# A change to a kernel

A Trainium2 kernel in Tile. Each change is traced through the code before it is run; then its result is given, and at the end why.

## The inputs

From the reference program:

~~~python
D_MODEL = 1024
BATCH = 1
SEQ = 512
DEPTH = 2
HEAD_DIM = 64
GRID_W = 64
Q_BLOCK = 128
ROPE_THETA = 10000.0
NORM_EPS = 1e-6
NEG_INF = -1e30
NUM_BUCKETS = 32
REL_MAX_DISTANCE = 1024
MLA_HEADS = 4
MLA_NOPE_DIM = 64
MLA_ROPE_DIM = 32
MLA_QK_DIM = MLA_NOPE_DIM + MLA_ROPE_DIM
MLA_V_DIM = 64
MLA_Q_RANK = 256
MLA_KV_RANK = 128
DIL_HEADS = 4
DIL_PATTERNS = ((128, 1), (512, 4), (2048, 16))
DIL_BLOCK = max(w // (2 * d) for w, d in DIL_PATTERNS)
GQA_HEADS = 4
GQA_KV_HEADS = 2
GQA_GROUP = GQA_HEADS // GQA_KV_HEADS
AXIAL_DIM = HEAD_DIM // 2
DIFF_HEADS = 4
DIFF_QK_DIM = HEAD_DIM // 2
DIFF_V_DIM = HEAD_DIM
NUM_BIAS_HEADS = DIL_HEADS + DIFF_HEADS
D_MIX = MLA_HEADS * MLA_V_DIM + DIL_HEADS * HEAD_DIM + GQA_HEADS * HEAD_DIM + DIFF_HEADS * DIFF_V_DIM
IN_COLS = sum(IN_SIZES)
N_GROUPS = 4
EXPERTS_PER_GROUP = 4
N_EXPERTS = N_GROUPS * EXPERTS_PER_GROUP
TOP_K = 2
D_FF_EXPERT = 512
kernel_name = 'hybrid_parallel_head_encoder'
~~~

The reference program's inputs, by name, type and shape:

~~~text
x: float32 [1, 512, 1024]
rel_bias: float32 [32, 8]
norm1_g: float32 [2, 1024]
w_in: float32 [2, 1024, 2464]
mla_q_norm_g: float32 [2, 256]
mla_kv_norm_g: float32 [2, 128]
mla_w_uq: float32 [2, 256, 384]
mla_w_ukv: float32 [2, 128, 512]
mla_qk_g: float32 [2, 2, 96]
dil_qk_g: float32 [2, 2, 64]
gqa_qk_g: float32 [2, 2, 64]
diff_qk_g: float32 [2, 2, 32]
diff_lambda: float32 [2, 4, 32]
diff_subln_g: float32 [2, 64]
mix_beta: float32 [2, 1024]
w_out: float32 [2, 1024, 1024]
norm2_g: float32 [2, 1024]
router_group_w: float32 [2, 1024, 4]
router_group_b: float32 [2, 4]
router_expert_w: float32 [2, 1024, 16]
router_expert_b: float32 [2, 16]
expert_w_gate: float32 [2, 16, 1024, 512]
expert_w_up: float32 [2, 16, 1024, 512]
expert_w_down: float32 [2, 16, 512, 1024]
~~~

## The kernel

This version passes the check below. Parts that the changes do not touch are left out, as marked.

~~~python
import math
from contextlib import ExitStack
import numpy as np
import concourse.bass as bass
import concourse.tile as tile
from concourse import mybir
from concourse._compat import with_exitstack
FT = mybir.dt.float32
FR = mybir.dt.float32r
BF = mybir.dt.bfloat16
I32 = mybir.dt.int32
AF = mybir.ActivationFunctionType
OP = mybir.AluOpType
AX = mybir.AxisListType
S = 512
D = 1024
NT = 4
EPS = 1e-6
NE = 16
# ... lines 20 to 31 stand in the diff
@with_exitstack
def hybrid_encoder(ctx: ExitStack, tc: tile.TileContext, I: dict, out: bass.AP, depth=2, dbg=None):
    nc = tc.nc
    V, A, G, PE, SP = nc.vector, nc.scalar, nc.gpsimd, nc.tensor, nc.sync
    cst = ctx.enter_context(tc.tile_pool(name="cst", bufs=1))
    wp = ctx.enter_context(tc.tile_pool(name="wp", bufs=4))
    drm = ctx.enter_context(tc.tile_pool(name="drm", bufs=1, space=bass.MemoryType.DRAM))
    ps = ctx.enter_context(tc.tile_pool(name="ps", bufs=2, space=bass.MemoryType.PSUM))
    ctx.enter_context(tc.manual_schedule())
    x_sb = cst.tile([128, NT, D], FT, name="x_sb")
# ... lines 42 to 45 left out
    iota = cst.tile([128, CAP], FT, name="iota")
    desc = cst.tile([128, 4], FT, name="desc")
    tokf = cst.tile([128, NT + 1], FT, name="tokf")
    tokb = cst.tile([128, NT, 2], BF, name="tokb")
# ... lines 50 to 58 left out
    def bias_steps(pq):
        with tc.tile_pool(name="bias", bufs=1, side="right", reuse_waits="tile") as bp:
# ... lines 61 to 68 left out
                    oh = bp.tile([32, 256], FT, name="oh")
# ... lines 70 to 83 left out
    def rstd(pool, ss, n, inv, name, E=V):
        x = "" if E is V else "g"
        v = pool.tile([128, n], FT, name=name + "v", tag="rsv" + x, bufs=1)
        y = pool.tile([128, n], FT, name=name + "y", tag=name + "y")
        f = pool.tile([128, n], FT, name=name + "f", tag="rsf" + x, bufs=1)
        ti = pool.tile([128, n], I32, name=name + "i", tag="rsi" + x, bufs=1)
        V.tensor_scalar(v, ss, inv, EPS, op0=OP.mult, op1=OP.add)
        V.tensor_scalar(ti, v.bitcast(I32), 1, None, op0=OP.logical_shift_right)
        V.tensor_scalar(y.bitcast(I32), ti, -1, 0x5f3759df, op0=OP.mult, op1=OP.add)
        for _ in range(3):
            if E is V:
                V.scalar_tensor_tensor(f, v, -0.5, y, op0=OP.mult, op1=OP.mult)
                V.tensor_tensor(f, f, y, op=OP.mult)
                V.scalar_tensor_tensor(y, f, 1.5, y, op0=OP.add, op1=OP.mult)
            else:
                E.tensor_tensor(f, y, y, op=OP.mult)
                E.tensor_tensor(f, f, v, op=OP.mult)
                E.tensor_scalar(f, f, -0.5, 1.5, op0=OP.mult, op1=OP.add)
                E.tensor_tensor(y, y, f, op=OP.mult)
        return y
    def split(hi, lo, src, E=V):
        A.activation(hi, src, AF.Copy)
        E.tensor_tensor(lo, src, hi.bitcast(FT), op=OP.subtract)
    class Weights:
        RAW, HL = 3, 6
        def __init__(self):
# ... lines 110 to 129 stand in the diff
                    r = pool.tile([128, 1024], FT, name="raw", bufs=bufs)[:, :k * n]
                elif self.spare and u < self.spare_upto:
                    self.where[u] = r = self.spare.pop(0)
# ... lines 133 to 139 stand in the diff
            while self.done < min(upto, self.loaded) and self.done < self.used + self.HL - self.held:
                u = self.done
                src, k, n, moe = self.spec[u]
                hi = wp.tile([128, 1024], FR, name="hi", bufs=self.HL)[:, :k * n]
                lo = wp.tile([128, 1024], FR, name="lo", bufs=self.HL)[:, :k * n]
                split(hi, lo, self.raw.pop(u), E)
                r = self.where.pop(u)
                if isinstance(r, bass.AP):
                    self.spare.append(r)
                self.hl[u] = (hi.rearrange("p (k n) -> p k n", k=k), lo.rearrange("p (k n) -> p k n", k=k))
                self.done += 1
                self.load(len(self.spec))
# ... lines 152 to 154 left out
        def room(self, n):
            self.held += n
            return [tuple(wp.tile([128, 1024], FR, name=nm, bufs=self.HL) for nm in ("hi", "lo")) for _ in range(n)]
        def free(self, upto):
            for u in range(self.used, upto):
# ... lines 160 to 165 stand in the diff
        us = [W.add(wv[:, k0:k0 + per, c:c + n], per, n, moe)
              for c in range(c0, c0 + parts * n, n) for k0 in range(0, kc, per)]
        wbase[key] = (us, per, n)
    def rows(key):
        us, per, n = wbase[key]
        return [(W.get(u)[0][:, j], W.get(u)[1][:, j]) for u in us for j in range(per)]
    MOE_ORDER = [(e, m) for i in range(NE + 1)
# ... lines 173 to 192 left out
    def mm3(pt, lhs, ws, first=True, last=True):
        n, tot = 0, 3 * len(ws)
        for (lh, ll), (wh, wl) in zip(lhs, ws):
            for a, b in ((lh, wh), (lh, wl), (ll, wh)):
                PE.matmul(pt, a, b, start=first and n == 0, stop=last and n == tot - 1)
                n += 1
    def turn(srcs, tag="tr"):
        pt = ps.tile([128, 512], FT, name="ptr", tag=tag)
        for i, s in enumerate(srcs):
            c = s.shape[-1]
            PE.transpose(pt[:c, i * 128:(i + 1) * 128], s, ident)
        return pt
    LATER = 100.0
    def warm(n):
        if n:
            pw = ps.tile([128, 512], FT, name="pw", tag="mm")
            for _ in range(n):
                PE.matmul(pw[:, :256], tri[:, 0], tri.rearrange("p a b -> p (a b)"), start=True, stop=True)
    class Filler:
        def __init__(self):
            self.q = []
        def add(self, gen):
            self.q.append(gen)
        def pump(self, budget):
            while self.q and budget > 0:
                try:
                    step = next(self.q[0])
                    budget -= 100 if step == 'turn' else step
                except StopIteration:
                    self.q.pop(0)
        def flush_but(self):
            while self.q:
                try:
                    if next(self.q[0]) == 'turn' and len(self.q) == 1:
                        break
                except StopIteration:
                    self.q.pop(0)
        def flush(self):
            self.pump(1e9)
    F = Filler()
    finish_x = None
    h2d = drm.tile([S, D], FT, name="h2d")
    xd = drm.tile([S, D], FT, name="xd")
    posd = drm.tile([2, S, NE], FT, name="posd")
    for layer in range(depth):
        last = layer == depth - 1
        dest = out.rearrange("b t d -> (b t) d") if last else xd
        stream = dest.rearrange("(t p) d -> p t d", p=128)
        lam_init = 0.8 - 0.6 * math.exp(-0.3 * layer)
        lg = cst.tile([128, NT, 20], FT, name="lg")
        moe_units = [u for e, m in MOE_ORDER for u in wbase[layer, e, m][0]]
        cm, cs = ExitStack(), ExitStack()
        with ExitStack() as c2:
            pq = c2.enter_context(tc.tile_pool(name=f"pq{layer}", bufs=1, space=bass.MemoryType.PSUM, reuse_waits="tile"))
# ... lines 247 to 264 stand in the diff
                    gt = gains[nm] = ap_.tile([128, n], FT, name=nm)
                    G.dma_start(gt, _bcast(I[nm][layer]))
                for nm, n in (('mla_qk_g', 96), ('dil_qk_g', 64), ('gqa_qk_g', 64), ('diff_qk_g', 32)):
                    gt = gains[nm] = ap_.tile([128, 2, n], FT, name=nm)
# ... lines 269 to 282 left out
                lt = sm.tile([128, 512], FT, name="sq", bufs=1)[:, :64].rearrange("p (a b) -> p a b", a=2)
# ... lines 284 to 297 left out
                    sq = sm.tile([128, 512], FT, name="sq", bufs=1)
# ... lines 299 to 319 left out
                h = ap_.tile([128, S], FR, name="qkh", bufs=5)
                l = ap_.tile([128, S], FR, name="qkl", bufs=5)
# ... lines 322 to 324 left out
            ring = {}
            def stacked(nm, j):
                if not ring:
                    a, b = ap_.tile([128, 3, S], FR, name="rq", tag="qm"), ap_.tile([128, 3, S], FR, name="rk", tag="km")
                    c, d = (ap_.tile([128, 2, S], FR, name=f"r{i}", tag=i) for i in ("vm", "v1"))
                    ring['qk'] = [c[:, 0], c[:, 1], a[:, 0], a[:, 1], a[:, 2], b[:, 0], d[:, 0], d[:, 1]]
# ... lines 331 to 337 stand in the diff
                def lower():
                    V.tensor_tensor(st[:, :, at:at + 32], src, st[:, :, :32].bitcast(FT), op=OP.subtract)
                def turned():
                    pt = turn([st[:, t].bitcast(FT) for t in range(NT)], "mm")
# ... lines 342 to 344 left out
            QK, TP = {}, {}
# ... lines 346 to 378 left out
            with ExitStack() as c3:
                hp = c3.enter_context(tc.tile_pool(name=f"hp{layer}", bufs=1, side="right", reuse_waits="tile"))
# ... lines 381 to 398 left out
                ss = sm.tile([128, NT], FT, name="ss1")
                rs, hs = {}, {}
                def square(t):
                    j = sm.tile([128, 512], FT, name="sq", bufs=1)
# ... lines 403 to 416 left out
                    pm = ps.tile([128, 512], FT, name="pm", tag="mm")[:, :n]
# ... lines 418 to 439 left out
                            sq = sm.tile([128, 512], FT, name="sq", bufs=1)
# ... lines 441 to 456 left out
                    pm = ps.tile([128, 512], FT, name="pm", tag="mm")
                    mm3(pm[:, :384], [(cT[c][0][:, ts_], cT[c][1][:, ts_]) for c in range(2)], rows((layer, 'uq')))
                    A.activation(qm[:, t].rearrange("p h d -> p (h d)"), pm[:, :384], AF.Copy)
                    pm = ps.tile([128, 512], FT, name="pm", tag="mm")
# ... lines 461 to 578 left out
                for _ in side:
                    pass
                del TP['hp']
            with ExitStack() as c3:
# ... lines 583 to 588 stand in the diff
                    Y[mi] = bp_.tile([128, NT, 256], FT, name="y", bufs=2)
                late = dict(wr=bp_.tile([128, 8, 20], FT, name="wr"), brg=bp_.tile([128, 28], FT, name="br"))
                late['beta'] = bp_.tile([128, D], FT, name="beta")
                new_m(0)
# ... lines 593 to 605 left out
                def beta_steps():
# ... lines 607 to 610 left out
                    yield 0
                class Unit:
                    def __init__(self, t, heads, v, bias, st):
                        self.t, self.heads, self.v, self.bias, self.st = t, heads, v, bias, st
# ... lines 615 to 621 stand in the diff
                            sc = pq.tile([128, S], FT, name="sc", tag="sc", bufs=3)
                            ts_ = slice(t * 128, (t + 1) * 128)
                            if len(qt) == 2:
                                PE.matmul(sc, qt[c][:, ts_], kt[c], start=True, stop=True)
# ... lines 626 to 660 left out
                    def turn(self):
                        pt = turn([self.p[:, k * 128:(k + 1) * 128] for k in range(NT)])
                        self.pT = tp.tile([128, S], FT, name="pT", bufs=2)
                        if self.t in (PTV if len(self.es) == 2 else (1, 3)):
                            V.tensor_copy(self.pT, pt)
                        else:
                            A.activation(self.pT, pt, AF.Copy)
                    def values(self):
# ... lines 669 to 677 stand in the diff
                    def head_out(self):
# ... lines 679 to 684 stand in the diff
                    split(mh[:, c], ml[:, c], pt)
                def finish(mi):
                    y, sl = Y[mi], slice(mi * 256, (mi + 1) * 256)
                    ss_ = sm.tile([128, NT], FT, name="yss")
                    if mi == 2:
                        for t in range(NT):
# ... lines 691 to 699 stand in the diff
                            G.tensor_tensor(sq, y[:, t:t + 2], y[:, t:t + 2], op=OP.mult)
                            yield LATER
                            V.tensor_reduce(ss_[:, t:t + 2], sq, axis=AX.X, op=OP.add)
                        r = rstd(sm, ss_, NT, 1.0 / 256, "yr", G)
# ... lines 704 to 706 left out
                            G.tensor_tensor(y[:, t], y[:, t], late['beta'][:, sl], op=OP.mult)
                            yield LATER
                    if mi:
                        new_m(mi)
                    for c in range(2):
                        yield LATER
# ... lines 713 to 743 stand in the diff
                             for mi in mis for c in range(2)], rows((layer, 'out', mis[0], n)))
                    xs = x_sb[:, t, n * 512:(n + 1) * 512]
                    V.tensor_tensor(xs, xs, pm, op=OP.add)
                def outproj_steps(mis, order):
                    for i, (t, n) in enumerate(order):
                        outproj(mis, t, n)
                        if t == NT - 1:
                            W.free(wbase[layer, 'out', mis[0], n][0][-1] + 1)
# ... lines 752 to 770 stand in the diff
                                           ap=[[1023, 128], [1, 896]]))
                    return T
                TP['load'] = toep
                def part(q, sl):
                    return (q[0][sl], q[1][sl]) if isinstance(q, tuple) else q[sl]
                def ysl(mi, h):
                    if mi not in Y:
                        new_y(mi)
                    return Y[mi][:, :, h * 64:(h + 1) * 64]
# ... lines 780 to 791 stand in the diff
                for k, hd in enumerate(heads):
# ... lines 793 to 803 stand in the diff
                    for hd, j in todo.pop(i, []):
                        f = prepare(hd, j)
                        if f:
# ... lines 807 to 816 left out
                    for u in at(i, 1):
                        u.join()
                    while lows:
# ... lines 820 to 914 stand in the diff
            pq = c2.enter_context(tc.tile_pool(name=f"pr{layer}", bufs=2, space=bass.MemoryType.PSUM, reuse_waits="tile"))
            mp = c2.enter_context(tc.tile_pool(name=f"mo{layer}", bufs=1, side="right", reuse_waits="tile"))
# ... lines 917 to 924 stand in the diff
            B5 = [128, R5, 4]
            lv = lg.rearrange("p t (r e) -> p (t r) e", e=4)
            dsc = desc[:, None, :].to_broadcast(B5)
# ... lines 928 to 955 left out
            pos = mp.tile([128, NT, NE], FT, name="pos")
# ... lines 957 to 964 left out
            parts = mp.tile([128, NT, NE, 5], BF, name="parts")
# ... lines 966 to 981 left out
            def weights():
# ... lines 983 to 987 left out
                V.tensor_tensor(gap, mx2, mx1, op=OP.subtract)
                g4 = sm.tile([128, NT, 4], FT, name="g4")
                V.tensor_tensor(g4, gap.rearrange("p (t r) -> p t r", t=NT)[:, :, 1:], o1[:, :, 0], op=OP.mult)
# ... lines 991 to 996 stand in the diff
                wa = sm.tile([128, NT], FT, name="wa")
                V.tensor_scalar(wa, e2, 1.0, None, op0=OP.add)
                V.reciprocal(wa, wa)
                V.tensor_tensor(wt[:, :, 0], wa, gw, op=OP.mult)
                V.tensor_tensor(wt[:, :, 1], wt[:, :, 0], e2, op=OP.mult)
                first = sm.tile([128, NT, NE], FT, name="first")
                V.tensor_tensor(first, M, E2, op=OP.subtract)
                V.tensor_tensor(first, first, wt[:, :, 0:1].to_broadcast([128, NT, NE]), op=OP.mult)
                V.tensor_tensor(gate, E2, wt[:, :, 1:2].to_broadcast([128, NT, NE]), op=OP.mult)
                V.tensor_tensor(gate, gate, first, op=OP.add)
                in_parts(parts, gate, first)
# ... lines 1008 to 1014 stand in the diff
                def __init__(self, g, hots):
                    self.g, self.hots = g, hots
                def lists(self, parts, rows=True, gates=True):
                    c0, c1 = 0 if rows else 2, 5 if gates else 2
                    pl = pq.tile([128, 8], FT, name="pli", tag="pv")
                    for t in range(NT):
                        PE.matmul(pl[:CAP, c0:c1], self.hots[t], parts(t)[:, c0:c1], start=t == 0, stop=t == NT - 1)
                    if rows:
                        row, ix = sm.tile([128, 1], FT, name="row", bufs=2), sm.tile([128, 1], I32, name="ix", bufs=6)
                        V.tensor_reduce(row[:CAP], pl[:CAP, 0:2], axis=AX.X, op=OP.add)
                        V.tensor_scalar(ix[:CAP], row[:CAP], 8192.0, None, op0=OP.add)
                        self.rows = bass.IndirectOffsetOnAxis(ap=ix[:CAP, 0:1], axis=0)
                    if gates:
                        w = sm.tile([128, 1], FT, name="w", bufs=6)
                        V.tensor_reduce(w[:CAP], pl[:CAP, 2:5], axis=AX.X, op=OP.add)
                        self.w = w[:CAP]
# ... lines 1031 to 1033 left out
                def turn(self):
                    self.xh = sm.tile([128, 8, CAP], FR, name="xh", bufs=2)
                    self.xl = sm.tile([128, 8, CAP], FR, name="xl", bufs=2)
                    for k in range(0, 8, 4):
                        pt = ps.tile([128, 4, CAP], FT, name="ptg", tag="tr")
                        for j in range(4):
                            PE.transpose(pt[:, j], self.g[:CAP, (k + j) * 128:(k + j + 1) * 128], ident[:CAP, :CAP])
                        split(self.xh[:, k:k + 4], self.xl[:, k:k + 4], pt)
# ... lines 1042 to 1081 left out
            def overflow():
# ... lines 1083 to 1090 left out
                with tc.If(rounds > 1):
# ... lines 1092 to 1094 left out
                    with tc.For_i(1, rounds):
                        V.tensor_scalar(off, off, float(CAP), None, op0=OP.add)
                        with tc.For_i(0, NE) as e:
# ... lines 1098 to 1122 left out
                            for n in range(2):
                                for k in range(4):
                                    mm3(x.pd[n], [(x.hh[:, k], x.hl[:, k])],
                                        [weight(Wd[one, k * 128:(k + 1) * 128, n * 512:(n + 1) * 512]
                                                .rearrange("o p n -> (o p) n"))], first=k == 0, last=k == 3)
# ... lines 1128 to 1151 stand in the diff
                for i, u in enumerate(us):
                    W.split(u + 1)
                    end = e == NE - 1 and m != 'g'
                    if m == 'd':
# ... lines 1156 to 1168 left out
                    upto = moe_units[-1] + 1
                    if end and m == 'd' and i > 1:
                        upto += W.RAW
                    W.split(min(u + (AHEAD if end else W.HL), upto), G if (m, i) in GS and not end else V)
                    if m == 'g' and i == TH and e > 0:
# ... lines 1174 to 1183 stand in the diff
                        SP.dma_start(g1, _bcast(I['norm1_g'][layer + 1]))
                    if m == 'u' and i == 0 and e == NE - 1 and not last:
                        pt = ps.tile([128, NT, 128], FT, name="pto", tag="tr")
                        for t in range(NT):
# ... lines 1188 to 1206 left out
                        py = pq.tile([128, 512], FT, name="py", tag="sc", bufs=3)
# ... lines 1208 to 1211 left out
        W.moe_pools, W.spare = [], []
# ... lines 1213 to 1225 left out
    mult = (n <= 64).astype(np.int32) + ((n <= 256) & (n % 4 == 0)) + (n % 16 == 0)
# ... lines 1227 to 1236 left out
    pos = np.arange(S)
# ... lines 1238 to 1266 left out
    outs = []
# ... lines 1268 to 1275 left out
~~~

## The check

Each version is built for the chip and then run in the instruction-level simulator with its race detector on. The run must end, and the outputs must be finite and agree with the reference within bounds. A version can fail by a data race, a semaphore race, a deadlock, NaN or inf, wrong values, a read of memory that it has not written, or a refusal by the build. The simulator fills memory that was never written with NaN and refuses most reads of bytes that still belong to an earlier tile. Tile gives a tile its slot at its first write; tiles of one tag take their slots in the order in which the code first writes them, while other ready work may be reordered; a deadlock over slots is found when the kernel is built.

## Change 1, to the kernel above

~~~diff
--- before.py
+++ after.py
@@ -20,12 +20,18 @@
 FF = 512
 CAP = 96
 ROUNDS = -(-S // CAP)
-MOE_RAW = (17, 6)
+MOE_RAW = (4, 13, 6)
 TH = 2
 AHEAD = 3
 GS = (('d', 0), ('u', 1))
-WARM = (30, 10, 6, 30, 5, 34, 25, 5, 10, 14)
+WARM = (30, 10, 6, 30, 5, 18, 45, 5, 10, 14)
 PTV = (1,3)
+OUTS = (44, 46, 48, 50, 59, 60, 61, 62)
+WAIT2 = 1
+WAITP = 4
+STORES = ((13, 0, 1), (6, 1, 2), (1, 2, 3), (0, 3, 4))
+HOLD = 2
+MIX = "gg" + "dg" * 8 + "gggggg"
 CP = 704
 def _bcast(ap, n=128):
     return bass.AP(tensor=ap.tensor, offset=ap.offset, ap=[[0, n]] + [list(d) for d in ap.ap])
@@ -110,20 +116,20 @@
             self.spec, self.raw, self.hl, self.where = [], {}, {}, {}
             self.loaded = self.done = self.used = 0
             self.moe_pools = []
-            self.held = 0
+            self.held, self.paused = 0, False
             self.spare, self.spare_upto = [], 0
         def add(self, src, k, n, moe=False):
             self.spec.append((src, k, n, moe))
             return len(self.spec) - 1
-        def load(self, upto):
-            while self.loaded < min(upto, len(self.spec)):
+        def load(self, upto, q=SP, spare=False):
+            while self.loaded < min(upto, len(self.spec)) and not self.paused:
                 u = self.loaded
                 src, k, n, moe = self.spec[u]
                 held = list(self.where.values())
                 rooms = [(wp, self.RAW)]
                 if moe:
-                    rooms = self.moe_pools + rooms if self.moe_pools else []
-                free = [(p, n) for p, n in rooms if held.count(p) < n]
+                    rooms = self.moe_pools + rooms
+                free = [(p, n) for p, n in rooms if held.count(p) < n and not spare]
                 if free:
                     pool, bufs = free[0]
                     self.where[u] = pool
@@ -133,7 +139,7 @@
                     r = r[:, :k * n]
                 else:
                     break
-                SP.dma_start(r.rearrange("p (k n) -> p k n", k=k), src)
+                q.dma_start(r.rearrange("p (k n) -> p k n", k=k), src)
                 self.raw[u] = r
                 self.loaded += 1
         def split(self, upto, E=V):
@@ -160,6 +166,7 @@
                 del self.hl[u]
             self.used = upto
     W = Weights()
+    SPL = {1: V, 2: V, 3: G}
     wbase = {}
     def add_piece(key, w, c0, n, kc, per, moe=False, parts=1):
         wv = w.rearrange("(k p) n -> p k n", p=128)
@@ -247,18 +254,18 @@
             sm = cs.enter_context(tc.tile_pool(name=f"sm{layer}", bufs=2, side="right", reuse_waits="tile"))
             c4 = ExitStack()
             ap_ = c4.enter_context(tc.tile_pool(name=f"at{layer}", bufs=1, reuse_waits="tile"))
-            vm = ap_.tile([128, NT, 4, 64], FT, name="vm")
             def outputs(mi, nk, d, tag, vs=None):
                 qk = ap_.tile([128, NT, 256 + nk], FT, name=f"qk{mi}", tag=tag)
                 vs = ap_.tile([128, NT, nk], FT, name=f"v{mi}") if vs is None else vs
                 return (qk, qk[:, :, :256].rearrange("p t (h d) -> p t h d", d=d),
                         qk[:, :, 256:].rearrange("p t (h d) -> p t h d", d=d), vs)
+            oc = outputs(2, 128, 64, "qk2")
+            ca = ap_.tile([128, NT, 512], FT, name="ca", tag="pc")
+            vm = ap_.tile([128, NT, 4, 64], FT, name="vm")
             v1 = ap_.tile([128, NT, 256], FT, name="v1")
-            oc = outputs(2, 128, 64, "qk2")
             qm = ap_.tile([128, NT, 4, 96], FT, name="qm")
             km = ap_.tile([128, NT, 4, 96], FT, name="km")
             ob = outputs(1, 256, 64, "qk1", v1)
-            ca = ap_.tile([128, NT, 512], FT, name="ca", tag="pc")
             gains = {}
             def load_gains():
                 for nm, n in (('mla_q_norm_g', 256), ('mla_kv_norm_g', 128)):
@@ -331,7 +338,10 @@
                     ring['st'] = [b[:, i, :NT * 96].rearrange("p (t c) -> p t c", c=96) for i in (1, 2)]
                 src = O[3][1 if nm == 'qd' else 2][:, :, j]
                 st = ring['st'][0 if nm == 'qd' else 1]
-                q = ring['qk'][j % 4 * 2 + (nm == 'kd')]
+                if j < 6:
+                    q = ring['qk'][j % 4 * 2 + (nm == 'kd')]
+                else:
+                    q = ap_.tile([128, S], FR, name="qkh" if nm == 'qd' else "qkl", bufs=5)
                 at, step = (32, 64) if nm == 'qd' else (64, 32)
                 A.activation(bass.AP(tensor=st.tensor, offset=st.offset, ap=[list(st.ap[0]), [96, NT], [step, 2], [1, 32]]),
                              src[:, :, None].to_broadcast([128, NT, 2, 32]), AF.Copy)
@@ -583,6 +593,10 @@
                 bp_ = c3.enter_context(tc.tile_pool(name=f"bp{layer}", bufs=1, side="right", reuse_waits="tile"))
                 Y, mTs = {}, {}
                 def new_m(mi):
+                    if mi == 3:
+                        m = ap_.tile([128, 2, 2, S], FR, name="m3", tag="pc")
+                        mTs[mi] = (m[:, 0], m[:, 1])
+                        return
                     ml, mh = (bp_.tile([128, 2, S], FR, name=nm, bufs=2) for nm in ("ml", "mh"))
                     mTs[mi] = (mh, ml)
                 def new_y(mi):
@@ -615,7 +629,7 @@
                     def scores(self):
                         t = self.t
                         if t == 0:
-                            self.st['den'] = sm.tile([128, NT], FT, name="den", bufs=5)
+                            self.st['den'] = self.st['room']()
                         qt, kt = self.heads()
                         self.es = []
                         for c in range(len(qt)):
@@ -669,9 +683,9 @@
                         t, st = self.t, self.st
                         if t == 0:
                             if 'pv' not in TP:
-                                TP['pv'] = [pq.tile([128, 2, NT, 64], FT, name="pv", tag="pv"), 0]
-                            TP['pv'][1] ^= 1
-                            st['pv'] = TP['pv'][0][:, TP['pv'][1]]
+                                TP['pv'], TP['halves'] = pq.tile([128, 2, NT, 64], FT, name="pv", tag="pv"), [0, 1]
+                            st['half'] = TP['halves'].pop(0)
+                            st['pv'] = TP['pv'][:, st['half']]
                         for k in range(NT):
                             PE.matmul(st['pv'][:, t], self.pT[:, k * 128:(k + 1) * 128], self.v(k),
                                       start=k == 0, stop=k == NT - 1)
@@ -679,6 +693,7 @@
                         den, y, st = self.st['den'], self.st['y'](), self.st
                         V.reciprocal(den, den)
                         V.tensor_tensor(y, st['pv'], den[:, :, None].to_broadcast([128, NT, 64]), op=OP.mult)
+                        TP['halves'].append(st['half'])
                 def turn_m(mi, c, tag="mm"):
                     mh, ml = mTs[mi]
                     pt = turn([Y[mi][:, t, c * 128:(c + 1) * 128] for t in range(NT)], tag)
@@ -691,9 +706,12 @@
                             sq = sm.tile([128, 512], FT, name="sq", bufs=1)
                             A.activation(sq[:, :256], y[:, t], AF.Square, accum_out=ss_[:, t:t + 1])
                         yield LATER
-                        r = rstd(sm, ss_, NT, 1.0 / 256, "yr")
+                        r = rstd(sm, ss_, NT, 1.0 / 256, "yr", G)
+                        yield LATER
                         for t in range(NT):
                             V.scalar_tensor_tensor(y[:, t], y[:, t], r[:, t:t + 1], late['beta'][:, sl], op0=OP.mult, op1=OP.mult)
+                        for _ in range(WAIT2):
+                            yield LATER
                     else:
                         for t in range(0, NT, 2):
                             sq = sm.tile([128, 512], FT, name="sq", bufs=1).rearrange("p (t d) -> p t d", t=2)
@@ -713,31 +731,109 @@
                         turn_m(mi, c)
                     if dbg and layer == 0 and 'mixed' in dbg:
                         SP.dma_start(dbg['mixed'][:, sl].rearrange("(t p) c -> p t c", p=128), y)
-                def finish_pair(pr):
-                    E = V if pr == 1 else G
-                    sl = slice(768 + pr * 128, 768 + (pr + 1) * 128)
-                    y = Y[3][:, :, pr * 128:(pr + 1) * 128]
+                def finish_pair():
+                    sl = slice(768, 896)
+                    y = Y[3][:, :, :128]
                     yv = y.rearrange("p t (h d) -> p t h d", h=2)
-                    B8 = [128, NT, 2, 64]
                     sq = sm.tile([128, 512], FT, name="sq", bufs=1).rearrange("p (t h d) -> p t h d", t=NT, h=2)
                     ss_ = sm.tile([128, NT, 2], FT, name="yss")
-                    E.tensor_tensor(sq, yv, yv, op=OP.mult)
-                    if E is G:
+                    G.tensor_tensor(sq, yv, yv, op=OP.mult)
+                    yield LATER
+                    V.tensor_reduce(ss_, sq, axis=AX.X, op=OP.add)
+                    r = rstd(sm, ss_.rearrange("p t h -> p (t h)"), NT * 2, 1.0 / 64, "yr", G)
+                    rv = r.rearrange("p (t h) -> p t h", t=NT)
+                    G.tensor_tensor(yv, yv, rv[:, :, :, None].to_broadcast([128, NT, 2, 64]), op=OP.mult)
+                    G.tensor_tensor(y, y, late['beta'][:, None, sl].to_broadcast([128, NT, 128]), op=OP.mult)
+                    for _ in range(WAITP):
                         yield LATER
-                    V.tensor_reduce(ss_, sq, axis=AX.X, op=OP.add)
-                    r = rstd(sm, ss_.rearrange("p t h -> p (t h)"), NT * 2, 1.0 / 64, "yr", E)
-                    rv = r.rearrange("p (t h) -> p t h", t=NT)
-                    E.tensor_tensor(yv, yv, rv[:, :, :, None].to_broadcast(B8), op=OP.mult)
-                    E.tensor_tensor(y, y, late['beta'][:, None, sl].to_broadcast([128, NT, 128]), op=OP.mult)
-                    if E is G:
-                        yield LATER
-                        yield LATER
-                    if pr == 0:
-                        new_m(3)
-                    yield 'turn'
-                    turn_m(3, pr, "tr" if pr else "mm")
-                    if dbg and layer == 0 and 'mixed' in dbg:
-                        SP.dma_start(dbg['mixed'][:, sl].rearrange("(t p) c -> p t c", p=128), y)
+                    new_m(3)
+                    turn_m(3, 0, "tr")
+                def last_pair(t, sts):
+                    sl, ts_ = slice(896, 1024), slice(t * 128, (t + 1) * 128)
+                    y, d = Y[3][:, t, 128:], den2[:, :, t]
+                    V.reciprocal(d, d)
+                    ss_ = sm.tile([128, 2], FT, name="yss")
+                    sq = sm.tile([128, 512], FT, name="sq", bufs=1)
+                    for j, st in enumerate(sts):
+                        V.tensor_scalar(y[:, j * 64:(j + 1) * 64], st['pv'][:, t], den2[:, j, t:t + 1], None, op0=OP.mult)
+                    for j in range(2):
+                        A.activation(sq[:, :64], y[:, j * 64:(j + 1) * 64], AF.Square, accum_out=ss_[:, j:j + 1])
+                    yield
+                    E = V if t == NT - 1 else G
+                    r = rstd(sm, ss_, 2, 1.0 / 64, "yr", E)
+                    if E is V:
+                        for j in range(2):
+                            yj = y[:, j * 64:(j + 1) * 64]
+                            V.scalar_tensor_tensor(yj, yj, r[:, j:j + 1], late['beta'][:, 896 + j * 64:960 + j * 64],
+                                                   op0=OP.mult, op1=OP.mult)
+                    else:
+                        yv = y.rearrange("p (h d) -> p h d", h=2)
+                        G.tensor_tensor(yv, yv, r[:, :, None].to_broadcast([128, 2, 64]), op=OP.mult)
+                        G.tensor_tensor(y, y, late['beta'][:, sl], op=OP.mult)
+                    yield
+                    if t == NT - 1 and dbg and layer == 0 and 'mixed' in dbg:
+                        SP.dma_start(dbg['mixed'][:, 768:].rearrange("(t p) c -> p t c", p=128), Y[3])
+                    mh, ml = mTs[3]
+                    pt = turn([y])
+                    split(mh[:, 1, ts_], ml[:, 1, ts_], pt[:, :128])
+                    yield
+                    close_out(t)
+                    A.activation(sq2().bitcast(BF), x_sb[:, t], AF.Square, accum_out=ss2[:, t:t + 1])
+                    yield
+                    turn_x(t)
+                    if t < NT - 1:
+                        open_out(t + 1)
+                    r = rstd(sm, ss2[:, t:t + 1], 1, 1.0 / D, "r2", E)
+                    yield
+                    logits(t, r)
+                    normed(t, r)
+                def sq2():
+                    return sm.tile([128, 512], FT, name="sq", bufs=1)
+                ss2 = sm.tile([128, NT], FT, name="ss1")
+                den2 = sm.tile([128, 2, NT], FT, name="den2", bufs=1)
+                opened = []
+                def open_out(t):
+                    ts_ = slice(t * 128, (t + 1) * 128)
+                    for n in range(2):
+                        pm = ps.tile([128, 512], FT, name="pm", tag="mm")
+                        mm3(pm, [(mTs[2][0][:, c, ts_], mTs[2][1][:, c, ts_]) for c in range(2)],
+                            rows((layer, 'out', 2, n)), last=False)
+                        opened.append(pm)
+                    if t == NT - 1:
+                        W.free(wbase[layer, 'out', 2, 1][0][-1] + 1)
+                def close_out(t):
+                    ts_ = slice(t * 128, (t + 1) * 128)
+                    for n in range(2):
+                        pm = opened.pop(0)
+                        mm3(pm, [(mTs[3][0][:, c, ts_], mTs[3][1][:, c, ts_]) for c in range(2)],
+                            rows((layer, 'out', 3, n)), first=False)
+                        xs = x_sb[:, t, n * 512:(n + 1) * 512]
+                        V.tensor_tensor(xs, xs, pm, op=OP.add)
+                    if t == NT - 1:
+                        W.free(wbase[layer, 'out', 3, 1][0][-1] + 1)
+                def open_steps():
+                    open_out(0)
+                    yield 0.7
+                def turn_x(t):
+                    for k in range(0, 8, 4):
+                        pt = turn([x_sb[:, t, (k + j) * 128:(k + j + 1) * 128] for j in range(4)])
+                        A.activation(late['xT'][t % 2][:, k:k + 4], pt.rearrange("p (a b) -> p a b", b=128), AF.Copy)
+                def logits(t, r):
+                    pl = ps.tile([128, 512], FT, name="pl", tag="tr")[:, :20]
+                    for k in range(8):
+                        PE.matmul(pl, late['xT'][t % 2][:, k], late['wr'][:, k], start=k == 0, stop=k == 7)
+                    V.scalar_tensor_tensor(lg[:, t], pl, r, late['brg'][:, :20], op0=OP.mult, op1=OP.add)
+                def normed(t, r):
+                    h2, g2 = late['h2'][t % 2], late['g2']
+                    if t < NT - 1:
+                        V.scalar_tensor_tensor(h2, x_sb[:, t], r, g2, op0=OP.mult, op1=OP.mult)
+                    else:
+                        for sl in (slice(0, 512), slice(512, 1024)):
+                            A.activation(h2[:, sl], x_sb[:, t, sl], AF.Copy, scale=r)
+                            G.tensor_tensor(h2[:, sl], h2[:, sl], g2[:, sl], op=OP.mult)
+                    G.dma_start(h2d[t * 128:(t + 1) * 128], h2)
+                    if t < NT - 1:
+                        G.dma_start(stream[:, t], x_sb[:, t])
                 def outproj(mis, t, n):
                     pm = ps.tile([128, 512], FT, name="pm", tag="mm")
                     mm3(pm, [(mTs[mi][0][:, c, t * 128:(t + 1) * 128], mTs[mi][1][:, c, t * 128:(t + 1) * 128])
@@ -752,19 +848,6 @@
                         W.split(W.done + 1, G)
                         yield 0.7
                 NT_N = [(t, n) for n in range(2) for t in range(NT)]
-                def outproj_part(parts, t, n, tag="mm"):
-                    if tag == "sc":
-                        pm = pq.tile([128, 512], FT, name="sc", tag="sc", bufs=3)
-                    else:
-                        pm = ps.tile([128, 512], FT, name="pm", tag="mm")
-                    mm3(pm, [(mTs[mi][0][:, c, t * 128:(t + 1) * 128], mTs[mi][1][:, c, t * 128:(t + 1) * 128])
-                             for mi, c in parts], [rows((layer, 'out', mi, n))[c] for mi, c in parts])
-                    xs = x_sb[:, t, n * 512:(n + 1) * 512]
-                    V.tensor_tensor(xs, xs, pm, op=OP.add)
-                def out_late():
-                    for i, (t, n) in enumerate(NT_N):
-                        outproj_part([(2, 0), (2, 1), (3, 0)], t, n, "mm" if i % 5 < 2 else "sc")
-                        yield
                 def toep(h):
                     T = tp.tile([128, 896], FT, name="toep", bufs=2)
                     SP.dma_start(T, bass.AP(tensor=brep.tensor, offset=brep.offset + h * 128 * 1024 + 128,
@@ -780,12 +863,20 @@
                 units = []
                 for mi, h, prep, comps, v in heads:
                     st = dict(y=lambda mi=mi, h=h: ysl(mi, h))
+                    if mi == 3 and h > 1:
+                        st['room'] = lambda h=h: den2[:, h - 2]
+                    else:
+                        st['room'] = lambda: sm.tile([128, NT], FT, name="den", bufs=5)
                     def hfn(comps=comps):
                         return ([part(QK[q, i], sl) for q, k, i, j, sl in comps],
                                 [part(QK[k, j], sl) for q, k, i, j, sl in comps])
                     for t in range(NT):
                         units.append(Unit(t, hfn, v, (lambda mi=mi, h=h: TP[mi, h]) if mi in (1, 3) else None, st))
-                order = list(range(36)) + [48 + i // 2 if i % 2 == 0 else 36 + i // 2 for i in range(24)] + list(range(60, 64))
+                order = list(range(32))
+                g, d = list(range(32, 48)), list(range(48, 56))
+                for c in MIX:
+                    order.append((g if c == 'g' else d).pop(0))
+                order += [u for t in range(NT) for u in (56 + t, 60 + t)]
                 place = {u: i for i, u in enumerate(order)}
                 seq = [units[u] for u in order]
                 todo = {}
@@ -793,11 +884,11 @@
                     first, m = place[k * NT], len(hd[2])
                     for j in range(max(m, 1)):
                         if k:
-                            todo.setdefault(first - 6 + j if hd[0] == 3 else first - 3 + j, []).append((hd, j))
+                            todo.setdefault(first - (9 if hd[:2] == (3, 2) else 6) + j if hd[0] == 3 else first - 3 + j, []).append((hd, j))
                 def at(i, depth):
                     return [seq[j] for j in (i - depth - 1, i - depth) if 0 <= j < n and i == j + depth + (j >= 32 and depth > 1)]
                 n = len(seq)
-                F2, outs, turns, lows = Filler(), out_late(), {}, []
+                F2, F3, turns, lows, pairs = Filler(), Filler(), {}, [], []
                 for i in range(n + 4):
                     for f in turns.pop(i, []):
                         f()
@@ -820,95 +911,56 @@
                         lows.pop()()
                     for u in at(i, 3):
                         u.values()
-                        if u.t == NT - 1:
+                        mi, h = divmod(units.index(u) // NT, 4)
+                        if mi == 3 and h > 1:
+                            if h == 3:
+                                pairs.append(last_pair(u.t, (units[56].st, u.st)))
+                        elif u.t == NT - 1:
                             u.head_out()
-                            mi, h = divmod(units.index(u) // NT, 4)
                             if mi == 3:
-                                if h % 2:
-                                    F2.add(finish_pair(h // 2))
+                                if h == 1:
+                                    F2.add(finish_pair())
                             elif h == 3:
                                 F.add(finish(mi))
                                 if mi == 1:
-                                    F.add(outproj_steps([0, 1], NT_N))
-                    if i % 4 == 3:
+                                    F3.add(outproj_steps([0, 1], NT_N))
+                                elif mi == 2:
+                                    F.add(open_steps())
+                    if i % 4 == 3 or i > 56:
                         W.split(W.done + 1, G)
                     if i == 10:
                         late_loads()
+                    if i == 56:
+                        (g2, xt), = W.room(1)
+                        late['g2'] = g2.bitcast(FT)
+                        G.dma_start(late['g2'], _bcast(I['norm2_g'][layer]))
+                    if i == 64:
+                        late['h2'] = [bp_.tile([128, D], FT, name="h2", tag=nm, bufs=2) for nm in ("mh", "ml")]
+                        late['xT'] = [bp_.tile([128, 8, 128], FT, name="xT", tag="y", bufs=2),
+                                      xt.bitcast(FT).rearrange("p (k c) -> p k c", k=8)]
                     if i > 2:
                         F.pump(0.6)
-                        if i < n + 3:
-                            F2.pump(0.6)
-                    if i >= n + 2:
-                        F.flush()
-                        next(outs)
-                F2.flush_but()
-                for _ in outs:
-                    pass
-                W.free(wbase[layer, 'out', 2, 1][0][-1] + 1)
-                warm(WARM[3])
-                F2.flush()
+                        F2.pump(0.6)
+                        if i in OUTS and i > 43:
+                            F3.pump(0.6)
+                    for f in pairs:
+                        next(f, None)
+                W.paused = True
+                for i in range(5):
+                    for f in pairs:
+                        next(f, None)
+                    if i in SPL:
+                        W.split(W.done + 1, SPL[i])
+                W.held, W.paused = 0, False
                 c5.close()
                 c4.close()
                 for i, n_ in enumerate(MOE_RAW):
                     W.moe_pools.append((cm.enter_context(tc.tile_pool(name=f"w{i}{layer}", bufs=1, reuse_waits="tile")), n_))
-                w2 = W.moe_pools[0][0]
+                W.moe_pools.append(W.moe_pools.pop(0))
+                W.load(W.loaded + sum(MOE_RAW[1:]) + 1)
+                W.spare, W.spare_upto = [x_sb[:, t] for t in range(2)], moe_units[-1] - 20
+                W.load(W.loaded + 2, spare=True)
                 W.load(moe_units[-1] + 1)
-                ss = sm.tile([128, NT], FT, name="ss1")
-                wr, br = late['wr'], late['brg'][:, :20]
-                g2 = bp_.tile([128, D], FT, name="g2", tag="beta")
-                G.dma_start(g2, _bcast(I['norm2_g'][layer]))
-                xT = [bp_.tile([128, 8, 128], FT, name=f"xT{i}", tag="y", bufs=2) for i in range(2)]
-                def last_share(t):
-                    for n_ in range(2):
-                        outproj_part([(3, 1)], t, n_)
-                    j = sm.tile([128, 512], FT, name="sq", bufs=1)
-                    A.activation(j.bitcast(BF), x_sb[:, t], AF.Square, accum_out=ss[:, t:t + 1])
-                    SP.dma_start(stream[:, t], x_sb[:, t])
-                def factors(t):
-                    r = rstd(sm, ss[:, t:t + 2], 2, 1.0 / D, "r2")
-                    return {t: r[:, 0:1], t + 1: r[:, 1:2]}
-                def turn_x(t):
-                    for k in range(0, 8, 4):
-                        pt = turn([x_sb[:, t, (k + j) * 128:(k + j + 1) * 128] for j in range(4)])
-                        A.activation(xT[t % 2][:, k:k + 4], pt.rearrange("p (a b) -> p a b", b=128), AF.Copy)
-                def normed(t, r):
-                    rows_ = h2d[t * 128:(t + 1) * 128]
-                    h2 = bp_.tile([128, D], FT, name="h2", tag=("mh", "ml")[t % 2], bufs=2)
-                    if t > 1:
-                        V.scalar_tensor_tensor(h2, x_sb[:, t], r, g2, op0=OP.mult, op1=OP.mult)
-                        SP.dma_start(rows_, h2)
-                    else:
-                        A.activation(h2, x_sb[:, t], AF.Copy, scale=r)
-                        G.tensor_tensor(h2, h2, g2, op=OP.mult)
-                        G.dma_start(rows_, h2)
-                def logits(t, r):
-                    pl = pq.tile([128, 20], FT, name="pl", tag="pv")
-                    for k in range(8):
-                        PE.matmul(pl, xT[t % 2][:, k], wr[:, k], start=k == 0, stop=k == 7)
-                    V.scalar_tensor_tensor(lg[:, t], pl, r, br, op0=OP.mult, op1=OP.add)
-                last_share(0)
-                last_share(1)
-                turn_x(0)
-                last_share(2)
-                r = factors(0)
-                turn_x(1)
-                normed(0, r[0])
-                logits(0, r[0])
-                last_share(3)
-                W.free(wbase[layer, 'out', 3, 1][0][-1] + 1)
-                turn_x(2)
-                r.update(factors(2))
-                normed(1, r[1])
-                warm(WARM[7])
-                logits(1, r[1])
-                turn_x(3)
-                normed(2, r[2])
-                warm(WARM[8])
-                logits(2, r[2])
-                normed(3, r[3])
-                W.split(W.done + 2, G)
-                warm(WARM[8])
-                logits(3, r[3])
         if dbg and layer == 0 and 'x1' in dbg:
             SP.dma_start(dbg['x1'].rearrange("(t p) c -> p t c", p=128), x_sb)
         with ExitStack() as c2:
@@ -917,8 +969,7 @@
             sm = c2.enter_context(tc.tile_pool(name=f"ms{layer}", bufs=1, side="right", reuse_waits="tile"))
             xg = [mp.tile([128, D], FT, name="xg"), x_sb[:, NT - 1]]
             G.memset(xg[0], 0.0)
-            W.spare, W.spare_upto = [x_sb[:, t] for t in range(NT - 1)], moe_units[-1] - 20
-            W.load(len(W.spec))
+            W.spare.append(x_sb[:, NT - 2])
             if dbg and layer == 0 and 'lg' in dbg:
                 SP.dma_start(dbg['lg'].rearrange("(t p) c -> p t c", p=128), lg)
             R5 = NT * 5
@@ -991,6 +1042,7 @@
                 e2 = sm.tile([128, NT], FT, name="e2")
                 V.tensor_reduce(e2, g4, axis=AX.X, op=OP.add)
                 A.activation(e2, e2, AF.Exp)
+                W.load(len(W.spec), A)
                 gw = sm.tile([128, NT], FT, name="gw")
                 V.tensor_reduce(gw, ge, axis=AX.X, op=OP.add)
                 V.reciprocal(gw, gw)
@@ -1008,7 +1060,7 @@
                 if dbg and layer == 0 and 'wt' in dbg:
                     SP.dma_start(dbg['wt'].rearrange("(t p) c -> p t c", p=128), wt)
             def one_hot(p):
-                ohe = sm.tile([128, CAP], BF, name="ohe", bufs=8)
+                ohe = sm.tile([128, CAP], BF, name="ohe", bufs=NT)
                 V.tensor_scalar(ohe, iota, p, None, op0=OP.is_equal)
                 return ohe
             class Expert:
@@ -1128,24 +1180,28 @@
                             x.store()
             X = {}
             def hots(e):
-                X[e] = [one_hot(pos[:, t, e:e + 1]) for t in range(NT)]
+                oh = sm.tile([128, NT, CAP], BF, name="oh", bufs=2)
+                V.tensor_tensor(oh, iota[:, None].to_broadcast([128, NT, CAP]),
+                                pos[:, :, e, None].to_broadcast([128, NT, CAP]), op=OP.is_equal)
+                X[e] = [oh[:, t] for t in range(NT)]
             def start(e):
                 X[e] = Expert(xg[e % 2], X[e])
-                X[e].lists(lambda t: parts[:, t, e], gates=e > 0)
+                X[e].lists(lambda t: parts[:, t, e] if e else tokb[:, t], gates=e > 0)
                 X[e].gather()
             hots(0)
             start(0)
+            G.dma_start(stream[:, NT - 1], x_sb[:, NT - 1])
+            W.split(W.done + 2, G)
             hots(1)
             count_rounds()
             weights()
-            X[0].lists(lambda t: parts[:, t, 0], rows=False)
             warm(WARM[6])
-            overflow()
-            W.split(W.done + 1)
-            warm(WARM[4])
             X[0].turn()
             W.split(W.done + 1)
+            X[0].lists(lambda t: parts[:, t, 0], rows=False)
             start(1)
+            W.split(W.done + 1)
+            overflow()
             W.split(W.done + 2)
             for e, m in MOE_ORDER:
                 us = wbase[layer, e, m][0]
@@ -1174,10 +1230,9 @@
                         X[e - 1].turn_hidden()
                     if m == 'u' and i == 1 and e + 1 < NE:
                         X[e + 1].turn()
-                    if (m, i) in (('u', 0), ('u', 2)) or e == 0 and (m, i) in (('g', 0), ('g', 2)):
-                        s = e + (3 if m == 'u' else 2)
-                        if s < NE:
-                            (start if i else hots)(s)
+                    for s, todo in ((e + 3, (('u', 0), ('u', 2))),) + (((2, (('g', 2), ('u', 0))),) if e == 0 else ()):
+                        if (m, i) in todo and s < NE:
+                            (start if (m, i) == todo[1] else hots)(s)
                     if m == 'g' and i == 0 and e == NE - 1 and not last:
                         (place, g1), = W.room(1)
                         g1 = g1.bitcast(FT)
~~~

### Trace

1. The hunks, in order.
 - Constants: `MOE_RAW` becomes three pools (4, 13, 6), still 23 buffers. `OUTS`, `MIX`, `WAIT2` and `WAITP` are new; `HOLD` and `STORES` have no printed use.
 - `Weights`: a `paused` flag, a queue argument, a `spare` argument, and MoE units may now load into `wp`.
 - `ap_` tiles are reordered. `stacked` gives j of 6 and 7 tiles from `qkh`/`qkl`.
 - `new_m(3)` uses tag `pc`. `den` comes from `st['room']`. The `pv` halves become a list.
 - `finish(2)` uses G for its rstd. `finish_pair` serves pair 0 only, and `last_pair` streams pair 1 per token block.
 - The unit order and the `F3` schedule change. `W.room(1)` at i = 56 gives `g2` and `xt`.
 - The serial tail is replaced by `pairs`. The MoE start has batched one-hots and a moved `overflow()`.

2. Tag `pc`. `ca` is 4·512·4 = 8192 bytes per partition, and `m3` is 2·2·512·4 = 8192. The roles match: `m[:, 0]` is hi and `m[:, 1]` is lo. `turn_m(3, 0)` writes c = 0 and `last_pair` writes c = 1 for each t, both before `close_out(t)`.

3. Unit places. Units 32..47 are head family 2 and 48..63 family 3. `MIX` has 2+8+6 = 16 g and 8 d, so places 32..55 are filled. Unit 55 is at place 48, unit 47 at 55. Places 56..63 hold 56, 60, 57, 61, 58, 62, 59, 63. From place 32 on, values of place j run at i = j+4.

4. `pv` halves. Can `TP['halves'].pop(0)` meet an empty list? In family 2, h0 is at 32, 33, 35, 37, h1 at 39 to 45, h2 at 47, 49, 50, 51, h3 at 52 to 55. In family 3, h0 is at 34 to 40 and h1 at 42 to 48. Never more than two are open. Both halves are back after i = 59, and units 56 and 60 pop at i = 60 and 61. Closed by `TP['halves'].append(st['half'])`.

5. `opened`. `finish(2)` is added at i = 59. Its steps are squares at 59, rstd at 60, the V product at 61, `new_m` at 62, `turn_m(2, 0)` at 63 and `turn_m(2, 1)` at 64, after which `open_steps` runs at 64. `last_pair(0)` starts at 61 and calls `close_out(0)` at 64, after `F.pump`. Pair 0 opens block 1 at 65 and pair 1 closes it at 66. Pair 1 opens block 2 at 67, closed in the first extra trip; pair 2 opens block 3 in the second, closed in the third. Pair 3 makes its last step in the fifth. The two `mm` buffers suffice.

6. Reused tags. `xT` under `y` follows Y0..Y3, so it takes Y2's slot, read last at i = 64, and is written at 65. `h2` under `mh`/`ml` takes the slots of `mTs[1]`, read last at i = 62. These releases precede the writes in code order.

7. Now `hi`, with six buffers. A unit holds 1024 columns, so an `out` piece of four row chunks by 512 is two units and one of two chunks is one unit. The out units are: out0 n0 (2), out0 n1 (2), out2 (2), out3 (2).
 `outproj_steps` yields 0.7 against a budget of 0.6, so one (t, n) runs per pump. `OUTS` therefore places n = 0 at 44, 46, 48, 50 and n = 1 at 59, 60, 61, 62.

8. How many `hi` tiles live at i = 56? Splits run until `self.done < self.used + self.HL - self.held` fails. With `held` 0 in the printed lines of layer 0, the six are full before i = 50: out0 (4) and out2 (2). At i = 50, t = 3 frees out0 n0, and `W.split(W.done + 1, G)` splits out3 n0: five. At i = 51, `i % 4 == 3` splits out3 n1: six. At 55 no room is left.
 Live at 56: out0 n1 (2), out2 (2), out3 (2), all with readers still to come.

9. At i = 56 `(g2, xt), = W.room(1)` asks for a seventh, and `G.dma_start(late['g2'], ...)` writes it at once. `room` raises `held`, which stops later splits but takes no earlier one back. The earliest release is out0 n1, after the PE reads of (3, 1) at i = 62. `xt` is written only at i = 67, so its side has room.

10. Does a late slot merely stall? The G queue waits at the DMA of i = 56. No G work is printed for 57..59. At i = 60 `finish(2)` issues `r = rstd(sm, ss_, NT, 1.0 / 256, "yr", G)`, whose G products stand behind that DMA. At i = 61 V runs `V.scalar_tensor_tensor(y[:, t], y[:, t], r[:, t:t + 1], ...)`, which waits for `r`.
 PE must still reach `F3.pump` of 62. The `mm` buffer it needs was last used at 60 and is emptied by V at 60, before the block. The transpose and scores of 62 use data produced before V's stop, as far as the printed lines show.

11. What about `values` at 62? It runs before `F3.pump` and writes `st['pv'][:, t]` for unit 57. At the end of 61 `last_pair(0)` has V read `st['pv'][:, 0]`, behind the blocked product. The `pv` tile is 2·4·64·4 = 2048 bytes, one bank. The Trainium skill's PSUM page says that two engines in one bank and quadrant collide even at disjoint columns, so the accesses must be ordered. Tile orders same-bank pairs of two engines within a tile. PE at 62 therefore waits for V at 61.

12. The circle: DMA of `g2` (G) ← slot of out0 n1 ← PE outproj at 62 ← PE `values` at 62 ← V read of `pv` at 61 ← V product at 61 ← G rstd at 60 ← DMA of `g2`. The kernel runs under `tc.manual_schedule()`. If that keeps the code's order, the circle closes; a build walking that order also meets the `g2` write before any release. Reordering G's rstd ahead of the DMA would break the circle. The printed lines do not settle that builder behaviour.

13. MoE start. `oh` has two buffers: `hots(2)` follows the second `X[0].lists`, and `hots(3)` takes the slot of `hots(1)`, read by `start(1)`. At e = 0, `('u', 0)` runs `hots(3)`, then `start(2)`: correct. `tokb[:, t]` supplies the two columns that a rows-only list reads. The store of `x_sb[:, NT - 1]` is issued before `start(1)` gathers into it. The buffers of `overflow()` after `start(1)` are in left-out lines.

14. Weighing. The tiles of steps 2 to 6 close. The seventh `hi` tile of steps 8 to 12 does not: its slot comes only from work later in code order, and that work depends on the queue that waits. The forecast is a deadlock over the `hi` slots, with doubt over scheduling freedom and any hidden use of `held`.

Verdict before the run: it deadlocks (chance of passing: 40 in 100).

### Result

The version deadlocked.

~~~text
DeadlockException: Deadlock detected!
Tile raw_3498 (needed by I-3499, InstDMACopy from kernel.py::142) is waiting for a slot of tag 'raw' (without tag= or offset=, a tile's tag is its name) of pool 'wp' (bufs=3); all of that tag's slots are held by raw_1649, raw_3022, raw_3058.
Tile hi_3228 (needed by I-3230, InstDMACopy from kernel.py::936) is waiting for a slot of tag 'hi' (without tag= or offset=, a tile's tag is its name) of pool 'wp' (bufs=6); all of that tag's slots are held by hi_1436, hi_1472, hi_1536, hi_1645, hi_3018, hi_3054.
If the tiles on a line above must be live at the same time, raise bufs= for their tag or give some of them another tag.
  line 1326, in kernel: with _tile.TileContext(nc) as tc:
~~~

## Trying a fix

Steps 8 and 9: `hi_3228` is the tile of `g2`; the six holders are out0 n1, out2 and out3. `raw_3498` is a follower behind splits that need `hi`. The DMA must follow the `W.free` of i = 62; the reservation by `W.room(1)` stays at 56.

~~~diff
--- before.py
+++ after.py
@@ -934,4 +934,5 @@
                         (g2, xt), = W.room(1)
                         late['g2'] = g2.bitcast(FT)
+                    if i == 63:
                         G.dma_start(late['g2'], _bcast(I['norm2_g'][layer]))
                     if i == 64:
~~~

At i = 62 the last `outproj` releases two `hi` slots; `held` of 1 lets one split follow, so five are live and `g2` takes the sixth at 63, behind its releasers. `normed(0)` reads it at 66. On the `lo` side `xt` at 67 takes the sixth likewise. The remaining risk is a second fault in the MoE start, likely in left-out `overflow()` buffers, or in pool reuse. Chance of passing: 77 in 100.

The patched version passed the check.

The run confirms that the `g2` write, placed behind the last outproj, finds a slot; on a chip it was not run. The patch cures the fault for the check and keeps the reservation at 56. Behind the `W.free` of i = 62 is one place that works; the runs do not show that the DMA must stand there, as the try says, and that no earlier place or other queue would do. Directly after `F3.pump(0.6)` at 62 would also be behind the release.

## Why change 1 failed

A slot is taken at the first write, as the text under the check states, and reserving one with `held` does not empty one: the release must come from work that does not depend on that write. Before the change, `g2` was a `bp_` tile under tag `beta`, loaded after the attention loop and after `finish_pair` had used `late['beta']`, so no weight tile held its slot.

On a chip. The build stops while the instructions are being ordered, so no program exists and nothing reaches a chip.

The trace in hindsight. The forecast was right. Steps 8 and 9 decided it: six live `hi` tiles at i = 56 and a seventh written there.

Step 7 rests partly on left-out `add_piece` calls for the unit widths; the four older and two newer holders fit its count. Step 12 left open whether the code's order is kept; the first run settles that the wait is not resolved, though neither run confirms the links through `r` and `pv`. Step 1 is loose on `wp`: the old line also let MoE units load there once `moe_pools` was filled, and the change drops that condition. The trace did not foresee the `raw` line. Step 13's doubt about `overflow()` brought no failure in the patched version under this check.

To carry over. When a change borrows a buffer from a rotating tag, count the live tiles at its first write and find the next release; if that release is later in code order, check whether it depends on that write, or on work that stands behind it in its queue.
